# A change to a kernel

A Trainium2 kernel in raw Bass. Each change is traced through the code before it is run; then its result is given, and at the end why.

## The inputs

From the reference program:

~~~python
D_MODEL = 1024
BATCH = 1
SEQ = 2048
DEPTH = 1
MEM_LEN = 256
SB_HEADS = 4
SB_HEAD_DIM = 128
SB_WIDTH = SB_HEADS * SB_HEAD_DIM
Q_BLOCK = 128
POOL_WINDOWS = (2, 4, 8, 16)
POOL_GROUPS = 4
POOL_GROUP_DIM = 128
POOL_WIDTH = POOL_GROUPS * POOL_GROUP_DIM
LRU_BLOCKS = 8
LRU_BLOCK_DIM = 64
LRU_WIDTH = LRU_BLOCKS * LRU_BLOCK_DIM
CONV_WIDTH = 4
LRU_C = 8.0
XA_HEADS = 4
XA_HEAD_DIM = 128
XA_WIDTH = XA_HEADS * XA_HEAD_DIM
N_BRANCH = 4
BRANCH_WIDTH = 512
DN_ALPHA = (2 * DEPTH) ** 0.25
DN_BETA = (8 * DEPTH) ** -0.25
LN_EPS = 1e-5
SPLIT_SIZES = (SB_WIDTH, SB_WIDTH, SB_WIDTH, SB_WIDTH, POOL_WIDTH, POOL_WIDTH, LRU_WIDTH, LRU_WIDTH, XA_WIDTH, XA_WIDTH, N_BRANCH * D_MODEL)
IN_WIDTH = 10 * 512 + N_BRANCH * D_MODEL
kernel_name = 'hybrid_stickbreak_pool_rglru_memxattn'
_drawn_inputs = setup_inputs
def setup_inputs(seed: int = 0) -> dict:
    key = jax.random.key(seed)
    ks = jax.random.split(key, 20)
    f32 = jnp.float32
    nrm = lambda k, shape, fan_in, mult=1.0: jax.random.normal(k, shape, f32) * (fan_in ** -0.5) * mult
    x = jax.random.normal(ks[0], (BATCH, SEQ, D_MODEL), f32)
    mem = jax.random.normal(ks[1], (BATCH, MEM_LEN, D_MODEL), f32)
    w_in = nrm(ks[2], (DEPTH, D_MODEL, IN_WIDTH), D_MODEL)
    w_pool = nrm(ks[3], (DEPTH, POOL_GROUPS, POOL_GROUP_DIM, POOL_GROUP_DIM), POOL_GROUP_DIM)
    pool_scale = 1.0 + 0.02 * jax.random.normal(ks[4], (DEPTH, POOL_WIDTH), f32)
    conv_w = nrm(ks[5], (DEPTH, CONV_WIDTH, LRU_WIDTH), CONV_WIDTH)
    conv_b = 0.01 * jax.random.normal(ks[6], (DEPTH, LRU_WIDTH), f32)
    w_rg = nrm(ks[7], (DEPTH, LRU_BLOCKS, LRU_BLOCK_DIM, LRU_BLOCK_DIM), LRU_BLOCK_DIM)
    b_rg = 0.01 * jax.random.normal(ks[8], (DEPTH, LRU_WIDTH), f32)
    w_ig = nrm(ks[9], (DEPTH, LRU_BLOCKS, LRU_BLOCK_DIM, LRU_BLOCK_DIM), LRU_BLOCK_DIM)
    b_ig = 0.01 * jax.random.normal(ks[10], (DEPTH, LRU_WIDTH), f32)
    a_c = jax.random.uniform(ks[11], (DEPTH, LRU_WIDTH), f32, minval=0.9, maxval=0.999)
    sig = a_c ** (1.0 / LRU_C)
    lru_L = jnp.log(sig) - jnp.log1p(-sig)
    w_mem_kv = nrm(ks[12], (DEPTH, D_MODEL, 2 * XA_WIDTH), D_MODEL)
    w_branch = nrm(ks[13], (DEPTH, N_BRANCH, BRANCH_WIDTH, D_MODEL), BRANCH_WIDTH, DN_BETA)
    w_out = nrm(ks[14], (DEPTH, D_MODEL, D_MODEL), D_MODEL, DN_BETA)
    ln_g = 1.0 + 0.02 * jax.random.normal(ks[15], (DEPTH, D_MODEL), f32)
    ln_b = 0.02 * jax.random.normal(ks[16], (DEPTH, D_MODEL), f32)
    return {'x': x, 'mem': mem, 'w_in': w_in, 'w_pool': w_pool, 'pool_scale': pool_scale,
            'conv_w': conv_w, 'conv_b': conv_b, 'w_rg': w_rg, 'b_rg': b_rg, 'w_ig': w_ig, 'b_ig': b_ig,
            'lru_L': lru_L, 'w_mem_kv': w_mem_kv, 'w_branch': w_branch, 'w_out': w_out,
            'ln_g': ln_g, 'ln_b': ln_b}
def setup_inputs(seed=0):
    import zlib
    import numpy as np
    out = dict(_drawn_inputs(seed))
    spreads = {}
    factors = {'mem': 6.048,
     'pool_scale': 200.0,
     'conv_b': 200.0,
     'b_rg': 200.0,
     'b_ig': 200.0,
     'w_mem_kv': 5.701,
     'ln_g': 23.431,
     'ln_b': 23.421,
     'conv_w': 25.984,
     'w_rg': 64.0,
     'w_ig': 37.592,
     'lru_L': 44.536}
    for name, (base, spread) in spreads.items():
        noise = np.random.default_rng([zlib.crc32(name.encode()), seed]).standard_normal(out[name].shape)
        drawn = base * np.exp(spread * noise) if base else spread * noise
        out[name] = __import__('jax').numpy.asarray(drawn.astype(out[name].dtype))
    for name, factor in factors.items():
        out[name] = (out[name] * factor).astype(out[name].dtype)
    return out
~~~

## The kernel

This version passes the check below. Parts that the changes do not touch are left out, as marked.

~~~python
from contextlib import ExitStack
import concourse.bass as bass
from concourse import mybir
F32 = mybir.dt.float32
F32R = mybir.dt.float32r
ALU = mybir.AluOpType
ACT = mybir.ActivationFunctionType
AX_X = mybir.AxisListType.X
P = 128
SEQ = 2048
D = 1024
MEM = 256
HALVES = 2
T = SEQ // HALVES
C = 512
NC = T // C
KD = D // P
# ... lines 18 to 20 left out
FT = D // P
TB = T // P
SCALE = float(P) ** -0.5
LN_EPS = 1e-5
LRU_C = 8.0
ALPHA = 2.0 ** 0.25
ROWS_UP = 4.0
# ... lines 28 to 46 left out
NU = 14
PLAIN = {B11: (0, 0), B11 + 1: (2, 0), B21: (4, 0), B21 + 1: (6, 0), B22: (4, 1), B22 + 1: (6, 1)}
PLACE = (0, 1, 2, 3, 8, 9, 4, 5, 6, 7, 10, 11, 12, 13)
SUM_ORDER = ((T1, T1 + 1, T3, T2, T4, T3 + 1, T2 + 1, T4 + 1), (T3, T3 + 1, T1, T1 + 1, T2, T2 + 1, T4, T4 + 1))
HI_ORDER = ((0, 1, 2, 3, 4, 10, 6, 5, 11, 7, 8, 9, 12, 13), (4, 5, 0, 1, 10, 11, 2, 3, 6, 7, 8, 9, 12, 13))
LO_ORDER = ((0, 1, 2, 3, 4, 6, 5, 7, 10, 8, 9, 11, 12, 13), (4, 5, 0, 1, 2, 3, 6, 7, 8, 9, 10, 11, 12, 13))
# ... lines 53 to 59 stand in the diff
PROMPT = (4, 5, 8, 9)
def wait_if(engine, semaphore, count):
    if count > 0:
        engine.wait_ge(semaphore, count)
def steps_of(half):
    out = []
# ... lines 66 to 71 left out
STEPS = [steps_of(h) for h in range(HALVES)]
# ... lines 73 to 95 left out
    part = sum(share_of(half, t) for t in range(min(s + 1, NS[half] + TAIL)))
# ... lines 97 to 107 left out
def build(nc, xt, xrow, memt, w8, w4, wgate, wpool, prm, cst, ln_g, ln_b, out):
    with ExitStack() as ctx:
# ... lines 110 to 113 left out
        def sem(name):
            return ctx.enter_context(nc.semaphore(name))
        XBH = [at(f"XBH{b}", 8 * PLACE[b], [2, C], F32R) for b in range(NU)]
        XBL = [at(f"XBL{b}", 8 * PLACE[b] + 4, [2, C], F32R) for b in range(NU)]
        XBS = {b: at(f"XBS{b}", 8 * PLACE[b] + 4, [2, C]) for b in range(NU) if b not in PLAIN}
        RAW = [at(f"RAW{p}", 112 + 4 * p, [KD, P]) for p in range(2)]
        WH1, WHS, WH2 = at("WH1", 120, [KD, P], F32R), at("WHS", 124, [2 * KD, P], F32R), at("WH2", 132, [4, P], F32R)
        WL1, WLS, WL2 = at("WL1", 134, [KD, P], F32R), at("WLS", 138, [2 * KD, P], F32R), at("WL2", 146, [4, P], F32R)
        SR = at("SR", 138, [2 * KD, P])
        R = 148
        RC = R + 71.25
# ... lines 125 to 130 left out
        IDENT = at("IDENT", RC + 1, [P])
        NEVER = at("NEVER", RC + 1.5, [P])
        COUNT = at("COUNT", RC + 2, [len(WINDOWS), HALO])
        PRM = at("PRM", RC + 2.25, [KB, P_ALL])
# ... lines 135 to 138 left out
        SM2 = at("SM2", RC + 2.90625, [64])
        STATS = at("STATS", RC + 3.15625, [TB, 12])
        ST = [at(f"ST{i}", R + 4 * i, [T]) for i in range(3)]
        STL = [at(f"STL{i}", R + 4 * i, [T], F32R) for i in range(3)]
# ... lines 143 to 152 left out
        VC = at("VC", R + 68.0625, [BLOCKS, 2, P], F32R)
        GT = [ST[1], ST[2], ST[0], at("GT3", R + 28, [T])]
        YH = [at(f"YH{h}", R + k, [T], F32R) for h, k in enumerate((40, 32, 36, 44))]
        MB = [at(f"MB{i}", R + 60.25 + 4 * i, [T]) for i in range(2)]
        PS = [at(f"PS{i}", R + 32 + 4.0625 * i, [HALO + T]) for i in range(2)]
        PLH = at("PLH", R + 40.125, [T], F32R)
        PLL = at("PLL", R + 44.125, [T], F32R)
        PU = at("PU", R + 48.25, [HALO + T])
        PG = [at(f"PG{i}", R + 52.3125 + 4 * i, [T]) for i in range(2)]
        WPR = at("WPR", R, [HEADS, P])
        WPH = at("WPH", R + 2, [HEADS, P], F32R)
        WPL = at("WPL", R + 28, [HEADS, P], F32R)
# ... lines 165 to 167 left out
        XC = [at(f"XC{i}", R + 32 + 4 * i, [T]) for i in range(2)]
# ... lines 169 to 171 left out
        WGR = at("WGR", R + 68.25, [P])
        XQH = at("XQH", R + 32, [T], F32R)
        PR = [at(f"PR{c}", R + 36 + 4 * c, [C // P, MEM]) for c in range(NC)]
        PTH = [at(f"PTH{c}", R + k, [MEM // P, C], F32R) for c, k in enumerate((44, 60.25))]
        PTL = [at(f"PTL{c}", R + k, [MEM // P, C], F32R) for c, k in enumerate((0, 64.25))]
        XQL = at("XQL", R + 48, [T], F32R)
        XQR = at("XQR", R + 48, [T])
        AG = [at(f"AG{i}", R + 52 + 4 * i, [T]) for i in range(2)]
        KM = [at(f"KM{i}", R + 68.25 + i, [MEM], F32R) for i in range(2)]
        VM = [at(f"VM{i}", R + k, [MEM // P, P], F32R) for i, k in enumerate((70.25, 28))]
        WO = [[at(f"WO{i}H", 32 * i, [KD, C], F32R), at(f"WO{i}L", 32 * i + 16, [KD, C], F32R)] for i in range(2)]
        MERGED = at("MERGED", 64, [FT, T])
        MH = [at(f"MH{i}", 96 + 4 * i, [KD, P], F32R) for i in range(2)]
        ML = [at(f"ML{i}", 104 + 4 * i, [KD, P], F32R) for i in range(2)]
        LNG = at("LNG", R + 28, [D])
        LNB = at("LNB", R + 16, [D])
        RES = [at(f"RES{i}", R + k, [D]) for i, k in enumerate((20, 64.25, 24))]
        OR = [at(f"OR{i}", k, [KD, P]) for i, k in enumerate((112, 116, 120, 134, 124, 138, 128, 142))]
        XBE = {b: at(f"XBE{b}", R + k, [2, C]) for b, k in ((T3, 0), (T3 + 1, 12), (T1, 4), (T1 + 1, 8))}
        XRAW = [at(f"XRAW{j}", R + 32 + 8 * j, [2, T]) for j in range(KD // 2)]
        CRAW = at("CRAW", 96, [C_ALL])
        MW = at("MW", 32, [MEM_TILES, KD, P])
        MRAW = at("MRAW", R + 8, [KD, MEM])
        KMA = [at(f"KMA{i}", R + 24 + 4 * i, [HEADS, MEM], F32R) for i in range(2)]
        VMA = [at(f"VMA{i}", R + k, [HEADS, MEM // P, P], F32R) for i, k in enumerate((16, 64.25))]
        pk_q = nc.dram_tensor("pk_q", (HALVES, HEADS, P, T), F32).ap()
# ... lines 198 to 203 left out
        def bank(name, n=1):
            return ctx.enter_context(nc.psum_tensor(name, [P, n * C], F32))
        J = [bank(f"J{i}") for i in range(3)]
        ZZ, JX, AO = bank("ZZ", 2), bank("JX"), bank("AO", 2)
        Z0, Z1, ACC, OB = ZZ[:, 0:C], ZZ[:, C:2 * C], AO[:, 0:C], AO[:, C:2 * C]
        ZB, TB_ = [Z0, Z1], [JX, ACC]
# ... lines 210 to 215 stand in the diff
        x_in, t_raw, x_hi, x_lo = [sem(f"x_in{i}") for i in range(KD // 2)], sem("t_raw"), sem("x_hi"), sem("x_lo")
        big_raw = [sem(f"big_raw{k}") for k in range(FT)]
        c_in, c_made, exp_l, small = sem("c_in"), sem("c_made"), sem("exp_l"), sem("small")
        m_in, mw_first = [sem(f"m_in{i}") for i in range(4)], sem("mw_first")
        mv_first, mv_second = sem("mv_first"), sem("mv_second")
        mk_hi, mk_kept = sem("mk_hi"), sem("mk_kept")
        mk_done, mk_free, mv_done, mv_free = sem("mk_done"), sem("mk_free"), sem("mv_done"), sem("mv_free")
        q_kept, k_kept, y_kept = sem("q_kept"), sem("k_kept"), sem("y_kept")
        v_kept = [sem("v_hi_kept"), sem("v_lo_kept")]
        k_hi, k_lo, q_in, q_hi, q_lo = sem("k_hi"), sem("k_lo"), sem("q_in"), sem("q_hi"), sem("q_lo")
        k_in, v_in = [sem(f"k_in{i}") for i in range(2)], sem("v_in")
        y_back = sem("y_back")
        v_tr, v_hi, v_blk = sem("v_tr"), sem("v_hi"), sem("v_blk")
        z_done, z_masked, share_done = sem("z_done"), sem("z_masked"), sem("share_done")
        scan_done, w_done, ones_made = sem("scan_done"), sem("w_done"), sem("ones_made")
        wt_done, wt_hi, wt_lo, pv_done = sem("wt_done"), sem("wt_hi"), sem("wt_lo"), sem("pv_done")
        sig, sil, y_f, y_hi, y_lo = sem("sig"), sem("sil"), sem("y_f"), sem("y_hi"), sem("y_lo")
        b_raw, b_hi, b_lo = [sem(f"b_raw{i}") for i in range(2)], sem("b_hi"), sem("b_lo")
        branch_done, gate_sig, mu_done, merged = sem("branch_done"), sem("gate_sig"), sem("mu_done"), sem("merged")
        m_kept, mb_in, m_back = [sem(f"m_kept{i}") for i in range(2)], [sem(f"mb_in{i}") for i in range(2)], sem("m_back")
        pw_in, pw_hi, pw_lo = sem("pw_in"), sem("pw_hi"), sem("pw_lo")
        pl_f, pl_hi, pl_lo, mix_done = sem("pl_f"), sem("pl_hi"), sem("pl_lo"), sem("mix_done")
        gw_in, xc_act, xc_f = sem("gw_in"), sem("xc_act"), sem("xc_f")
        gates_done, l_sig, l_act = sem("gates_done"), sem("l_sig"), sem("l_act")
        r_in, i_in, l_in = sem("r_in"), sem("i_in"), sem("l_in")
        l_var, l_root, l_scan = sem("l_var"), sem("l_root"), sem("l_scan")
        km_back, vm_back, xq_hi, xq_lo = sem("km_back"), sem("vm_back"), sem("xq_hi"), sem("xq_lo")
        sc_done, pt_hi, mx_done, ex_done = sem("sc_done"), sem("pt_hi"), sem("mx_done"), sem("ex_done")
        nm_done, tr_done, pt_done, xo_done = sem("nm_done"), sem("tr_done"), sem("pt_done"), sem("xo_done")
# ... lines 245 to 254 stand in the diff
        S_END = [first_step(half, HEADS) for half in range(HALVES)]
        G_END = [first_group(half, HEADS) for half in range(HALVES)]
        def y_count(half, n, h=KB):
            return half * NB * KB * NC + (n * KB + h) * NC
        def f_count(half, n, f=FT):
            return (half * NB + n) * FT + f
        def add_count(half, n, f=FT):
# ... lines 262 to 294 left out
        def _(sp):
# ... lines 296 to 334 left out
            def load_v(half, h, i):
                n, k = first_group(half, h) + i, STEPS[half][BLOCKS * i][1]
                if i == 0:
                    for kept in v_kept:
                        sp.wait_ge(kept, 16 * (half * HEADS + h + 1))
                    if h == 0:
                        wait_if(sp, o_out[1], 16 * 3 * half)
# ... lines 342 to 412 left out
            def order_gates(half, h):
# ... lines 414 to 421 left out
                lower, upper = slice(0, P // 2), slice(P // 2, P)
# ... lines 423 to 495 left out
            def load_memory(i):
                s = slice(i * KD // 4, (i + 1) * KD // 4)
                sp.dma_start(MRAW[:, s], memt[:, s]).then_inc(m_in[i], 16)
            def load_first(part, made):
                s = slice(part * KD // 2, (part + 1) * KD // 2)
                sp.dma_start(MW[:, 0, s].rearrange("p k n -> p (k n)"), w8[0, :, part * D // 2:(part + 1) * D // 2]
# ... lines 502 to 515 left out
            for part, made in enumerate((mv_first, mv_second)):
                s = slice(part * KD // 2, (part + 1) * KD // 2)
                for k in range(HEADS, MEM_TILES):
                    sp.dma_start(MW[:, k, s].rearrange("p k n -> p (k n)"), w8[k, :, part * D // 2:(part + 1) * D // 2]
# ... lines 520 to 525 left out
            for i in range(2):
                sp.dma_start(km_keep[i], KMA[i][:].rearrange("p h m -> p (h m)").bitcast(F32)).then_inc(mk_kept, 16)
            def keep_memory_values():
                sp.wait_ge(mv_free, MEM // P)
                for i in range(2):
                    sp.dma_start(vm_keep[i], VMA[i][:].rearrange("p h m d -> p (h m d)").bitcast(F32)).then_inc(mk_kept, 16)
            def store_rows(half, t):
# ... lines 533 to 539 stand in the diff
                pair(g0)
                def first_keys():
                    sp.wait_ge(mk_kept, 64)
                    sp.wait_ge(x_lo, NU * (half + 1))
                    for i in range(2):
                        load_k(half, 0, i)
# ... lines 546 to 563 left out
                sp.dma_start(LNB[:], ln_b.rearrange("(o d) -> o d", o=1).partition_broadcast(P)).then_inc(ln_in, 16)
                def load_res(t):
                    r = half * TB + t
                    sp.dma_start(RES[t % 3][:], xrow[r * P:(r + 1) * P, :]).then_inc(xr_in[t % 3], 16)
# ... lines 568 to 572 left out
                if half + 1 < HALVES:
# ... lines 574 to 579 left out
                for t in range(TB - 2 if half + 1 < HALVES else TB):
                    if t == TB - 3 and half + 1 < HALVES:
                        for p in range(2):
                            load_w(g0 + PAIRS + 1, p)
                    store_rows(half, t)
                    if t + 3 < TB:
# ... lines 586 to 592 stand in the diff
                (wh, wl), (xh, xl) = w, x
                nc.tensor.matmul(to, wh, xh, start=first, stop=True, skip_group_check=True)
                nc.tensor.matmul(to, wh, xl, start=False, stop=True, skip_group_check=True)
                return nc.tensor.matmul(to, wl, xh, start=False, stop=True, skip_group_check=True)
            def block_product(to, w, w0, b, first, ks):
                for k in ks:
                    mm = pass3(to[:], (w[0][:, w0 + k, :], w[1][:, w0 + k, :]), (XBH[b][:, k, :], XBL[b][:, k, :]),
                               first and k == 0)
                return mm
            ONE, SUMMED, TWO = (WH1, WL1), (WHS, WLS), (WH2, WL2)
            def piece(g, i, ks=(0, 1)):
# ... lines 604 to 609 left out
                elif i == 0:
# ... lines 611 to 614 left out
                    if l == 0 and half:
                        pe.wait_ge(row_free, 2 * TB * (half - 1) + 11)
# ... lines 617 to 636 left out
                mm = block_product(to, w, w0 + i % 2 * 2, i, i in (0, 2, 4, 12), ks)
                if ks[-1] == 0:
                    return
                if i % 2:
                    mm.then_inc(pr_done, 1)
                if l < 2 * HEADS and l % 2 and i in (10, 12):
                    turn(g, 0 if i == 10 else 1)
            def turn(g, part):
# ... lines 645 to 650 left out
                for j in range(4):
                    mm = nc.tensor.transpose(c[:, j * P:(j + 1) * P], v[:, (4 * part + j) * P:(4 * part + j + 1) * P],
                                             IDENT[:])
                mm.then_inc(v_tr, 1)
# ... lines 655 to 659 left out
            for h in range(HEADS):
                pe.wait_ge(big_raw[h] if h else mw_first, 16)
                for k in range(KD):
                    if h == 0 and k % 2 == 0:
                        pe.wait_ge(m_in[k // 2], 16)
                    if h == 0 and k == KD // 2:
                        pe.wait_ge(big_raw[0], 16)
                    mm = nc.tensor.matmul(KBANK[h][:, 0:MEM], MW[:, h, k, :], MRAW[:, k, :], start=k == 0,
                                          stop=k == KD - 1)
                mm.then_inc(mk_done, 1)
            def memory_all_values(m, ks):
                to = BR[0][m][:].rearrange("p (h d) -> p h d", h=HEADS)
                for k in ks:
                    if m == 0 and k in (0, KD // 2):
                        pe.wait_ge(mv_second if k else mv_first, 16 * HEADS)
                    mm = nc.tensor.matmul(to, MRAW[:, k, m * P:(m + 1) * P], MW[:, HEADS:, k, :], start=k == 0,
                                          stop=k == KD - 1)
                if ks.stop == KD:
                    mm.then_inc(mv_done, 1)
            def scores(half, h, s):
# ... lines 680 to 682 left out
                if s == 0:
# ... lines 684 to 686 left out
                    wait_if(pe, row_free, 2 * TB * half)
# ... lines 688 to 690 left out
                q = slice(c * C + j * P, c * C + (j + 1) * P)
                pass3(ZB[gs % 2][:, 0:C - a], (QH[:, q], QL[:, q]), (KC[n % 2][:, 0, a:C], KC[n % 2][:, 1, a:C]), True
                      ).then_inc(z_done, 1)
            def turned(half, h, s):
# ... lines 695 to 699 left out
                for b in range(n // P):
                    w = REST[:, j, n - P * (b + 1):n - P * b]
                    mm = nc.tensor.transpose(TB_[gs % 2][:, b * P:(b + 1) * P], w, IDENT[:])
                mm.then_inc(wt_done, 1)
            def values(half, h, i):
# ... lines 705 to 711 left out
                for b in range(blocks):
                    q = P if diag and b == j + 1 else 0
                    mm = pass3(OB[:, j * P + q:j * P + HALF], (VC[:, BLOCKS - 1 - b, 0, :], VC[:, BLOCKS - 1 - b, 1, :]),
                               (WTH[:, gp % 2, b, q:HALF], WTL[:, gp % 2, b, q:HALF]), diag and j == 0 and b == 0)
                mm.then_inc(pv_done, 1)
# ... lines 717 to 732 left out
            def branch(half, n, i):
                for p in range(2):
# ... lines 735 to 737 left out
                    for k in range(KB):
                        if f == 0:
                            pe.wait_ge(y_lo, (half * NB + n) * KB + k + 1)
                        for m, (w, y) in enumerate(((BH, YH), (BH, YL), (BL, YH))):
                            for c in range(NC):
                                mm = nc.tensor.matmul(BR[p][c][:], w[p][:, k, :], y[k][:, c * C:(c + 1) * C],
                                                      start=(k == 0 and m == 0), stop=(k == KB - 1 and m == 2))
                    mm.then_inc(branch_done, 1)
# ... lines 746 to 753 left out
            def mixing(half, h):
# ... lines 755 to 758 left out
                for c in range(NC):
                    s = slice(c * C, (c + 1) * C)
                    mm = pass3([Z0, Z1][c][:], (WPH[:, h, :], WPL[:, h, :]), (PLH[:, s], PLL[:, s]), True)
                mm.then_inc(mix_done, 1)
            def gates(half, h):
# ... lines 764 to 769 left out
                for c in range(NC):
                    for b in range(2):
                        rows = slice(b * P // 2, (b + 1) * P // 2)
                        mm = nc.tensor.matmul(BR[b][c][:], WGR[rows, :], XC[h % 2][rows, c * C:(c + 1) * C], start=True,
                                              stop=True)
                        if c:
                            mm.then_inc(gates_done, 1)
            def memory_scores(half, h):
# ... lines 778 to 783 left out
                for c in range(NC):
                    if c:
                        wait_if(pe, y_f, y_count(half, 3, h))
                    for t in range(C // P):
                        q = slice(c * C + t * P, c * C + (t + 1) * P)
                        to = BR[c][t // 2][:, (t % 2) * MEM:(t % 2 + 1) * MEM]
                        mm = pass3(to, (XQH[:, q], XQL[:, q]), (KM[0][:], KM[1][:]), True)
                        if t % 2:
                            mm.then_inc(sc_done, 1)
            def memory_turned(half, h):
                hh = half * HEADS + h
                for c in range(NC):
                    pe.wait_ge(nm_done, 4 * (NC * hh + c + 1))
                    for m in range(MEM // P):
                        for t in range(C // P):
                            mm = nc.tensor.transpose(BR[c][m][:, t * P:(t + 1) * P], PR[c][:, t, m * P:(m + 1) * P],
                                                     IDENT[:])
                        mm.then_inc(tr_done, 1)
            def memory_values(half, h):
# ... lines 803 to 805 left out
                for c in range(NC):
                    for m in range(MEM // P):
                        mm = pass3(BR[1][c][:], (VM[0][:, m, :], VM[1][:, m, :]), (PTH[c][:, m, :], PTL[c][:, m, :]), m == 0)
                    mm.then_inc(xo_done, 1)
            for half in range(HALVES):
                g0 = half * PAIRS
                pair(g0, {} if half else {2: lambda: memory_all_values(0, range(2)),
                                          4: lambda: (memory_all_values(0, range(2, KD)), memory_all_values(1, range(KD)),
# ... lines 814 to 829 left out
                def part_of(t, part, ks):
                    to = ROWS[(2 * t + part) % 8]
                    for k in ks:
                        mm = pass3(to[:], (MH[t % 2][:, k, :], ML[t % 2][:, k, :]), (WO[part][0][:, k, :],
                                                                                   WO[part][1][:, k, :]), k == 0)
                    return mm
                for t in range(TB - 2):
                    r = half * 2 * TB + 2 * t
                    if t == 0:
# ... lines 839 to 841 left out
                        for part in range(2):
                            pe.wait_ge(wo_dve, half * 6 + 4 * part + 2)
                            part_of(0, part, range(6))
                        pe.wait_ge(mt_lod, half * 3 + 2)
                        for part in range(2):
                            part_of(0, part, (6, 7)).then_inc(row_done, 1)
                        continue
                    if t == 1:
                        pe.wait_ge(mt_lod, half * 3 + 3)
                    else:
                        pe.wait_ge(mt_lop, half * 6 + t - 1)
                    for part in range(2):
                        if t == 2:
                            pe.wait_ge(mu_done, f_count(half, NB - 1))
# ... lines 856 to 867 stand in the diff
                act.add_instruction(mybir.InstLoadActFuncSet(
                    name=nc.get_next_instruction_name(), engine=mybir.EngineType.Activation,
                    act_func_set_id=number))
            def first_tile(g):
                if g > GLAST:
                    return
# ... lines 874 to 876 left out
            def sums_of(g, second):
                act.wait_ge(s_raw, 4 * g + (4 if second else 2))
                wait_if(act, pr_done, PRODUCTS * (g - 1) + (6 if second else 4))
                k = slice(8, 16) if second else slice(0, 8)
# ... lines 881 to 986 left out
            def split_keys(g):
# ... lines 988 to 991 left out
                elif half and h:
                    act.wait_ge(o_ready, TB * half)
# ... lines 994 to 1003 left out
            def unit_hi(half, u):
                raw, hi, lo = unit(half, u)
# ... lines 1006 to 1011 left out
                if u in PLAIN:
# ... lines 1013 to 1017 left out
                    else:
                        act.wait_ge(row_done, 2 * TB * half - (2 if u in (B11, B11 + 1) else 0))
                elif half:
                    if u in (T3, T3 + 1):
                        act.wait_ge(mt_lop, 6 * half)
                    elif u not in (T4, T4 + 1):
                        act.wait_ge(row_done, 2 * TB * half - (2 if u in (T1, T1 + 1) else 0))
                nc.scalar.copy(hi, raw).then_inc(x_hi, 1)
# ... lines 1026 to 1050 left out
            def shares(half, h, s):
# ... lines 1052 to 1061 left out
                if h == 0 and s < 2:
                    wait_if(act, o_ready, TB * half)
# ... lines 1064 to 1072 left out
            def load_queries(half, h):
                act.wait_ge(q_kept, 16 * (half * HEADS + h + 1))
                wait_if(act, z_done, first_step(half, h))
                if h == 0:
                    act.wait_ge(x_lo, NU * (half + 1))
                    act.wait_ge(mk_kept, 64)
                    wait_if(act, o_out[2], 16 * 2 * half)
                act.dma_start(QR[:], pk_q[half, h]).then_inc(q_in, 16)
            def split_queries(half, h):
                act.wait_ge(q_in, 16 * (half * HEADS + h + 1))
                if h == 0:
                    wait_if(act, o_out[0], 16 * 3 * half)
# ... lines 1085 to 1128 left out
            def split_out(half, k):
                act.wait_ge(big_raw[k], 16 * (half + (2 if k < HEADS else 1)))
                act.wait_ge(pr_done, PRODUCTS * PAIRS * (half + 1))
                nc.scalar.copy(WO[k // 4][0][:, :, (k % 4) * P:(k % 4 + 1) * P], OR[k][:]).then_inc(wo_hi, 1)
# ... lines 1133 to 1254 left out
            for half in range(HALVES):
# ... lines 1256 to 1301 left out
                def split_rows(t, ks):
# ... lines 1303 to 1306 left out
                    if t >= 2:
                        act.wait_ge(row_done, 2 * (half * TB + t - 1))
                    nc.scalar.copy(MH[t % 2][:, ks, :], MERGED[:, ks, t * P:(t + 1) * P]).then_inc(mt_hi, 1)
                def deviation(half, t):
                    act.wait_ge(var_done, half * TB + t + 1)
                    ln = LN[t % 2]
                    nc.scalar.activation(ln[:, L_STD:L_STD + 1], ln[:, L_VAR:L_VAR + 1], ACT.Sqrt).then_inc(std_done, 1)
                def scale_last():
                    act.wait_ge(inv_done, HALVES * TB)
                    t = TB - 1
                    upper = RES[t % 3][:, LAST:D]
                    nc.scalar.mul(upper, upper, LN[t % 2][:, L_INV:L_INV + 1]).then_inc(scaled, 1)
# ... lines 1319 to 1343 left out
        def _(dve):
            chain = [0]
            def link(ins):
                chain[0] += 1
                ins.then_inc(small, 1)
                dve.wait_ge(small, chain[0])
            V_ = nc.vector
            def unit_lo(half, u):
                raw, hi, lo = unit(half, u)
                dve.wait_ge(x_hi, NU * half + HI_ORDER[half].index(u) + 1)
                if u not in PLAIN:
# ... lines 1355 to 1359 left out
                    elif half and u not in (T4, T4 + 1):
                        dve.wait_ge(row_done, 2 * TB * half - (2 if u in (T1, T1 + 1) else 0))
                V_.tensor_tensor(lo, raw, hi.bitcast(F32), ALU.subtract).then_inc(x_lo, 1)
            def x_sum(half, u):
# ... lines 1364 to 1369 left out
                if half:
# ... lines 1371 to 1374 left out
                    else:
                        dve.wait_ge(row_done, 2 * TB * half)
# ... lines 1377 to 1383 left out
            def summed(g, j):
# ... lines 1385 to 1390 left out
                V_.tensor_tensor(d, bank[:], d, ALU.add).then_inc(ad_done, 1)
            def turned(g, part):
# ... lines 1393 to 1396 left out
                hi, lo = places(g // PAIRS, STL)[2], places(g // PAIRS, STL)[1]
# ... lines 1398 to 1443 left out
            def silu(half, n, h, raw):
                dve.wait_ge(sig, (half * NB + n) * KB + h + 1)
                y = Y[h if n else 2 + h % 2][:]
                V_.scalar_tensor_tensor(y, y, 1.0, raw, ALU.add, ALU.mult).then_inc(sil, 1)
# ... lines 1448 to 1451 left out
            def first_sums(second):
                a11, a12, a21, a22 = RAW[0][:, 0:4], RAW[0][:, 4:8], RAW[1][:, 0:4], RAW[1][:, 4:8]
                if not second:
                    dve.wait_ge(w_raw[1], 16)
                    V_.tensor_tensor(SR[:, 0:4], a21, a22, ALU.add).then_inc(s_raw, 1)
# ... lines 1457 to 1485 left out
            L = PRM[:, :, P_NSP]
# ... lines 1487 to 1489 left out
            def decay_rates():
# ... lines 1491 to 1498 left out
                for k in range(17, 0, -2):
                    link(V_.tensor_tensor(acc, acc, u, ALU.mult))
                    link(V_.tensor_scalar(acc, acc, 1.0 / k, None, ALU.add))
                link(V_.tensor_tensor(acc, acc, t, ALU.mult))
                link(V_.tensor_scalar(acc, acc, -2.0 * LRU_C, None, ALU.mult))
                link(V_.tensor_scalar(e, L, 0.0, LRU_C, ALU.min, ALU.mult))
                link(V_.tensor_tensor(PRM[:, :, P_NSP], acc, e, ALU.add))
                link(V_.tensor_scalar(PRM[:, :, P_NSPH], PRM[:, :, P_NSP], 0.5, None, ALU.mult))
                link(V_.tensor_scalar(PRM[:, :, P_BR:P_BI + 1], PRM[:, :, P_BR:P_BI + 1], 0.5, None, ALU.mult))
                link(V_.memset(HSTATE[:], 0.0))
            def masked(half, h, s):
# ... lines 1510 to 1513 left out
                V_.tensor_tensor(z, z, NEVER[:], ALU.add).then_inc(z_masked, 1)
            def remainder(half, h, s):
# ... lines 1516 to 1522 left out
                V_.tensor_tensor_scan(REST[:, j, 0:n + 1], KEEP[:, gs % 2, 0:n + 1], ZB[gs % 2][:, 0:1].broadcast_to([P, n + 1]),
                                      1.0 if diag else REST[:, j, before:before + 1], ALU.mult, ALU.bypass
                                      ).then_inc(scan_done, 1)
            def turned_lo(half, h, s):
                gs = first_step(half, h) + s
                c, k, j, a, diag, end = STEPS[half][s]
                n, p, q = j + 1 if diag else BLOCKS, gs // 2 % 2, slice(j % 2 * P, (j % 2 + 1) * P)
                if h == 0 and s < 2:
                    wait_if(dve, o_out[1], 16 * 3 * half)
# ... lines 1532 to 1535 left out
            def output(half, h, c):
# ... lines 1537 to 1539 left out
                V_.tensor_tensor(y, OB[:], y, ALU.mult).then_inc(y_f, 1)
            def rest_queries(half, h):
                dve.wait_ge(q_hi, half * HEADS + h + 1)
                V_.scalar_tensor_tensor(QL[:], QR[:], SCALE, QH[:].bitcast(F32), ALU.mult, ALU.subtract
# ... lines 1544 to 1568 left out
            def gated(half, n, f):
# ... lines 1570 to 1573 left out
                for c in range(NC):
                    s = slice(c * C, (c + 1) * C)
                    to = GT[f % 4][:, s] if n else MB[f % 2][:, s]
                    mm = V_.scalar_tensor_tensor(to, GT[f % 4][:, s], 1.0, BR[f % 2][c][:], ALU.add, ALU.mult)
                mm.then_inc(mu_done, 1)
            def add(half, n, f):
# ... lines 1580 to 1585 left out
                V_.tensor_tensor(to, MB[f % 2][:], GT[f % 4][:], ALU.add).then_inc(merged, 1)
# ... lines 1587 to 1590 left out
            def merge(half, n, after={}):
# ... lines 1592 to 1602 left out
                for i in range(2, 4):
                    for f in (2 * i - 4, 2 * i - 3):
                        gated(half, n, f)
                        add(half, n, f)
                    pair(g0 + i)
                if n < NB - 1:
                    for f in range(4, 8):
                        gated(half, n, f)
                        add(half, n, f)
# ... lines 1612 to 1620 left out
                add(half, n, 6)
                rest_rows(half, 0, slice(0, 6), 1)
                rest_out(half, 7)
                gated(half, n, 7)
                add(half, n, 7)
            def rest_out(half, k):
                s = slice((k % 4) * P, (k % 4 + 1) * P)
                hi, lo = (w[:, :, s] for w in WO[k // 4])
                dve.wait_ge(wo_hi, FT * half + k + 1)
                V_.tensor_tensor(lo, OR[k][:], hi.bitcast(F32), ALU.subtract).then_inc(wo_dve, 1)
            def windows(half, h, levels):
                hh, g = half * HEADS + h, half * PAIRS + POOL0 + h
                if 0 in levels:
                    dve.wait_ge(ad_done, 4 * g + 2)
                    if half:
                        link(V_.tensor_copy(PU[:, 0:HALO], PHALO[:, h, :]))
                    else:
                        if h == 0:
                            link(V_.memset(PU[:, 0:HALO], 0.0))
                        link(V_.tensor_copy(PHALO[:, h, :], PU[:, T:]))
                    wait_if(dve, pl_lo, hh)
                for m in levels:
                    if m <= h:
                        cur, nxt, lo, sh = PS[(m + 1) % 2] if m else PU, PS[m % 2], (2 << m) - 1, 1 << m
                        link(V_.tensor_tensor(nxt[:, lo:], cur[:, lo:], cur[:, lo - sh:HALO + T - sh], ALU.add))
            def differences(half, h):
                cur, dst = PS[h % 2], PS[POOL_OUT[h]]
                if half == 0:
                    link(V_.tensor_tensor(SM2[:, 0:HALO], cur[:, HALO:2 * HALO], COUNT[:, h, :], ALU.mult))
                    link(V_.tensor_tensor(dst[:, HALO:2 * HALO], SM2[:, 0:HALO], PU[:, HALO:2 * HALO], ALU.subtract))
                a = 2 * HALO if half == 0 else HALO
                V_.scalar_tensor_tensor(dst[:, a:], cur[:, a:], 1.0 / WINDOWS[h], PU[:, a:], ALU.mult,
                                        ALU.subtract).then_inc(pl_f, 1)
            def mixed(half, h):
                dve.wait_ge(mix_done, half * HEADS + h + 1)
                dve.wait_ge(sil, (half * NB + 1) * KB + h + 1)
                for c in range(NC):
                    y = Y[h][:, c * C:(c + 1) * C]
                    V_.scalar_tensor_tensor(y, [Z0, Z1][c][:], PRM[:, h, P_SCALE:P_SCALE + 1], y, ALU.mult, ALU.mult
                                            ).then_inc(y_f, 1)
            def convolve(half, h):
                xc, LU = XC[h % 2], LU_[h % 2]
                dve.wait_ge(xc_act, 3 * (half * HEADS + h) + 3)
                for j in range(1, TAPS):
# ... lines 1665 to 1668 left out
                    mm = V_.scalar_tensor_tensor(xc[:] if last else ZZ[:], LU[:, 1 + j:1 + j + T], PRM[:, h, j:j + 1], ZZ[:],
                                                 ALU.mult, ALU.add)
                    if not last:
                        link(mm)
                mm.then_inc(xc_f, 1)
            def variance(half, h):
# ... lines 1675 to 1677 left out
                V_.scalar_tensor_tensor(r, r, 1.0, AO[:], ALU.add, ALU.mult).then_inc(l_var, 1)
            def input_gate(half, h):
# ... lines 1680 to 1682 left out
                V_.scalar_tensor_tensor(LI[h][:], LI[h][:], 1.0, XC[h % 2][:], ALU.add, ALU.mult).then_inc(l_in, 1)
            def recur(half, h):
# ... lines 1685 to 1688 left out
                link(V_.scalar_tensor_tensor(r, r, 0.5 * ROOT_DOWN, LI[h][:], ALU.mult, ALU.mult))
                link(V_.tensor_copy(SM2[:, 0:1], HSTATE[:, h:h + 1]))
                link(V_.tensor_tensor_scan(LT[:], LA[:], r, SM2[:, 0:1], ALU.mult, ALU.add))
                V_.tensor_copy(HSTATE[:, h:h + 1], LT[:, T - 1:T]).then_inc(l_scan, 1)
                dve.wait_ge(l_scan, hh + 1)
            def recurred(half, h):
                dve.wait_ge(sil, (half * NB + 2) * KB + h + 1)
                for c in range(NC):
                    s = slice(c * C, (c + 1) * C)
                    V_.tensor_tensor(Y[h][:, s], LT[:, s], Y[h][:, s], ALU.mult).then_inc(y_f, 1)
# ... lines 1699 to 1707 left out
            def memory_norm(half, h):
                hh = half * HEADS + h
                for c in range(NC):
                    m = 16 * c
                    dve.wait_ge(ex_done, 4 * (NC * hh + c + 1))
                    link(V_.reciprocal(SM[:, m + 12:m + 16], SM[:, m + 8:m + 12]))
                    for t in range(C // P):
                        V_.tensor_scalar(PR[c][:, t, :], PR[c][:, t, :], SM[:, m + 12 + t:m + 13 + t], None,
                                         ALU.mult).then_inc(nm_done, 1)
            def memory_queries(half, h):
                dve.wait_ge(xq_hi, half * HEADS + h + 1)
                V_.scalar_tensor_tensor(XQL[:], XQR[:], SCALE, XQH[:].bitcast(F32), ALU.mult, ALU.subtract
# ... lines 1720 to 1730 left out
            def memory_output(half, h):
                hh = half * HEADS + h
                for c in range(NC):
# ... lines 1734 to 1736 left out
                    V_.tensor_tensor(y, BR[1][c][:], y, ALU.mult).then_inc(y_f, 1)
            def rest_rows(half, t, ks, count):
# ... lines 1739 to 1741 left out
                V_.tensor_tensor(ML[t][:, ks, :], MERGED[:, ks, t * P:(t + 1) * P], MH[t][:, ks, :].bitcast(F32),
                                 ALU.subtract).then_inc(mt_lod, 1)
            def residual(half, t, part):
                n, s = half * 2 * TB + row_number(t, part) + 1, slice(part * C, (part + 1) * C)
                dve.wait_ge(xr_in[t % 3], 16 * (half * (3, 3, 2)[t % 3] + t // 3 + 1))
                dve.wait_ge(row_done, n)
                V_.scalar_tensor_tensor(RES[t % 3][:, s], RES[t % 3][:, s], ROWS_UP * ALPHA, ROWS[(2 * t + part) % 8][:],
                                        ALU.mult, ALU.add).then_inc(row_free, 1)
                dve.wait_ge(row_free, n)
                V_.bn_stats(STATS[:, t, 6 * part:6 * part + 6], RES[t % 3][:, s]).then_inc(stat_done, 1)
            def spread(half, t):
                ln = LN[t % 2]
                dve.wait_ge(stat_done, half * 2 * TB + row_number(t, 1) + 1)
                link(V_.bn_aggr(ln[:, L_MEAN:L_VAR + 1], STATS[:, t, :].rearrange("p (c k) -> p c k", c=2)))
                V_.tensor_scalar(ln[:, L_VAR:L_VAR + 1], ln[:, L_VAR:L_VAR + 1], ROWS_UP ** 2 * LN_EPS, None, ALU.add
                                 ).then_inc(var_done, 1)
            def centred(half, t):
                ln = LN[t % 2]
                dve.wait_ge(ln_in, 32 * (half + 1))
                link(V_.scalar_tensor_tensor(RES[t % 3][:], RES[t % 3][:], ln[:, L_MEAN:L_MEAN + 1], LNG[:],
# ... lines 1762 to 1773 stand in the diff
                    unit_lo(half, 6)
                    unit_lo(half, 7)
                    for u in SUM_ORDER[half][6:]:
                        x_sum(half, u)
                    pair(g0, {1: lambda: [unit_lo(half, u) for u in (8, 9)],
                              5: lambda: [unit_lo(half, u) for u in (10, 11, 12, 13)],
                              13: lambda: (residual(half - 1, TB - 2, 1), spread(half - 1, TB - 2),
                                           centred(half - 1, TB - 2), normed(half - 1, TB - 2))})
                    pair(g0 + 1, {3: lambda: (residual(half - 1, TB - 1, 1), spread(half - 1, TB - 1)),
                                  10: lambda: centred(half - 1, TB - 1), 12: lambda: normed(half - 1, TB - 1)})
# ... lines 1784 to 1832 left out
                rest_rows(half, 0, slice(6, 8), 2)
                rest_rows(half, 1, slice(0, 8), 3)
                for t in range(TB - 2):
                    for part in range(2):
                        residual(half, t, part)
                    spread(half, t)
                    centred(half, t)
                    normed(half, t)
                    if t in (3, 4, 5) and half + 1 < HALVES:
                        for e in range(2):
                            x_sum(half + 1, (T3, T1, T2)[t - 3] + e)
                if half + 1 < HALVES:
                    for u in (4, 5, 0, 1, 2, 3):
                        unit_lo(half + 1, u)
# ... lines 1847 to 1857 stand in the diff
            def rest_of_first(g, parts=(0, 1)):
                pool.wait_ge(w_hi, 4 * g + 1)
                pool.wait_ge(a_lo, g)
                k = slice(parts[0] * 4, parts[-1] * 4 + 4)
                low = G_.tensor_tensor(WL1[:, k, :], RAW[0][:, k, :], WH1[:, k, :].bitcast(F32), ALU.subtract)
                if parts[-1]:
                    low.then_inc(a_lo, 1)
            def sum_raw(g, j):
                a11, a12, a21, a22 = RAW[0][:, 0:4], RAW[0][:, 4:8], RAW[1][:, 0:4], RAW[1][:, 4:8]
                a, b, op = ((a21, a22, ALU.add), (SR[:, 0:4], a11, ALU.subtract), (a12, SR[:, 4:8], ALU.subtract),
# ... lines 1868 to 1872 left out
            def rest_of_sums(g, second, parts=(0, 1)):
# ... lines 1874 to 1876 left out
                for part in parts:
                    k = slice(8 * second + 4 * part, 8 * second + 4 * part + 4)
# ... lines 1879 to 1917 left out
            def weights(half, h, s):
# ... lines 1919 to 1924 left out
                G_.tensor_tensor(w, w, SHARE[gs % 2][:, 0:n], ALU.mult).then_inc(w_done, 1)
# ... lines 1926 to 1940 left out
            def add(half, f):
# ... lines 1942 to 1944 left out
                G_.tensor_tensor(MERGED[:, f, :], MB[f % 2][:], GT[f % 4][:], ALU.add).then_inc(merged, 1)
            def merge(half, n, after={}):
# ... lines 1947 to 1962 left out
                if n == NB - 1:
                    add(half, 4)
                rest_b(half, n, 7)
                if n == NB - 1:
                    rest_out(half, 3)
                    add(half, 5)
# ... lines 1969 to 1974 left out
            def rest_out(half, k):
                s = slice((k % 4) * P, (k % 4 + 1) * P)
                hi, lo = (w[:, :, s] for w in WO[k // 4])
                pool.wait_ge(wo_hi, FT * half + k + 1)
                G_.tensor_tensor(lo, OR[k][:], hi.bitcast(F32), ALU.subtract).then_inc(wo_pool, 1)
            def rest_rows(half, t):
                pool.wait_ge(mt_hi, half * (TB + 1) + t + 2)
                G_.tensor_tensor(ML[t % 2][:], MERGED[:, :, t * P:(t + 1) * P], MH[t % 2][:].bitcast(F32),
                                 ALU.subtract).then_inc(mt_lop, 1)
            def finish_last():
                pool.wait_ge(scaled, 1)
                r = RES[(TB - 1) % 3][:, LAST:D]
                G_.tensor_tensor(r, r, LNB[:, LAST:D], ALU.add).then_inc(o_rest, 1)
            for half in range(HALVES):
# ... lines 1989 to 2003 left out
                for t in range(2, TB):
                    rest_rows(half, t)
                    if half + 1 == HALVES:
# ... lines 2007 to 2018 left out
                if half + 1 == HALVES:
# ... lines 2020 to 2022 left out
def kernel(**inputs):
# ... lines 2024 to 2028 left out
    w_in = _tiles(np, a["w_in"][0], D, a["w_in"].shape[2])
# ... lines 2030 to 2035 left out
    w8 = np.concatenate([_tiles(np, a["w_mem_kv"][0], D, 2 * HEADS * P), w_in[order],
                         _tiles(np, a["w_out"][0], D, D)])
    w4 = np.concatenate([_tiles(np, a["w_branch"][0, n], KB * P, D) for n in range(NB)])
    xt = x.reshape(HALVES, T, KD, P).transpose(0, 3, 2, 1)
    memt = a["mem"][0].reshape(MEM, KD, P).transpose(2, 1, 0)
# ... lines 2041 to 2063 left out
    out = nc.dram_tensor("out", (SEQ, D), F32, kind="ExternalOutput").ap()
    build(nc, *args, out)
    r = run_bass_kernel_spmd(nc, [arrays], core_ids=[0])
    return r.results[0]["out"].reshape(1, SEQ, D)
~~~

## The check

Each version is built for the chip and then run in the instruction-level simulator with its race detector on. The run must end, and the outputs must be finite and agree with the reference within bounds. A version can fail by a data race, a semaphore race, a deadlock, NaN or inf, wrong values, a read of memory that it has not written, or a refusal by the build. The simulator fills memory that was never written with NaN and refuses most reads of bytes that still belong to an earlier tile.

## Change 1, to the kernel above

~~~diff
--- before.py
+++ after.py
@@ -53,7 +53,7 @@
 BLOCKS = C // P
 HALF = C // 2
 KEPT = 4
-LAST = 768
+LAST, QUARTER = 896, D // 4
 TURN, TAIL = 3, 5
 LEAD = ((4, 4, 4, 4), (4, 2, 2, 2))
 AHEAD, BESIDE = 6, 3
@@ -210,6 +210,7 @@
         BR = [[Z0, Z1], [ACC, OB]]
         KBANK = [ACC, OB, JX, J[2]]
         ROWS = J + [JX, Z0, Z1, ACC, OB]
+        LAST_ROWS = [ROWS[7], ROWS[0]]
         w_raw, w_hi, s_raw = [sem(f"w_raw{i}") for i in range(2)], sem("w_hi"), sem("s_raw")
         a_lo, s_lo, t_lo = sem("a_lo"), sem("s_lo"), sem("t_lo")
         pr_done, cp_done, ad_done = sem("pr_done"), sem("cp_done"), sem("ad_done")
@@ -245,10 +246,11 @@
         wo_hi = sem("wo_hi")
         wo_dve, wo_pool = sem("wo_dve"), sem("wo_pool")
         mt_hi, mt_lod, mt_lop = sem("mt_hi"), sem("mt_lod"), sem("mt_lop")
-        row_done, row_free, stat_done = sem("row_done"), sem("row_free"), sem("stat_done")
+        row_part, row_done, row_free, stat_done = sem("row_part"), sem("row_done"), sem("row_free"), sem("stat_done")
         xr_in, ln_in, var_done, std_done = [sem(f"xr_in{i}") for i in range(3)], sem("ln_in"), sem("var_done"), sem("std_done")
         inv_done, scaled, o_ready, o_rest = sem("inv_done"), sem("scaled"), sem("o_ready"), sem("o_rest")
         o_out = [sem(f"o_out{i}") for i in range(3)]
+        LAST_STATS = SM2[:, 0:24]
         LN = [SM2[:, 32 + 8 * i:40 + 8 * i] for i in range(2)]
         L_MEAN, L_VAR, L_STD, L_INV = 0, 1, 2, 3
         GLAST = HALVES * PAIRS - 1
@@ -533,7 +535,11 @@
                 r = half * TB + t
                 sp.wait_ge(o_ready, r + 1)
                 if r == HALVES * TB - 1:
+                    sp.dma_start(out[r * P:(r + 1) * P, 0:C], RES[t % 3][:, 0:C]).then_inc(o_out[t % 3], 16)
+                    sp.wait_ge(o_ready, r + 2)
                     sp.wait_ge(o_rest, 1)
+                    sp.dma_start(out[r * P:(r + 1) * P, C:D], RES[t % 3][:, C:D]).then_inc(o_out[t % 3], 16)
+                    return
                 sp.dma_start(out[r * P:(r + 1) * P, :], RES[t % 3][:]).then_inc(o_out[t % 3], 16)
             for half in range(HALVES):
                 g0 = half * PAIRS
@@ -586,7 +592,7 @@
                         sp.wait_ge(o_out[t % 3], 16 * (half * (3, 3, 2)[t % 3] + t // 3 + 1))
                         load_res(t + 3)
             for s in range(3):
-                sp.wait_ge(o_out[s], 16 * HALVES * (3, 3, 2)[s])
+                sp.wait_ge(o_out[s], 16 * (HALVES * (3, 3, 2)[s] + (s == (TB - 1) % 3)))
         @block.tensor
         def _(pe):
             def pass3(to, w, x, first):
@@ -856,12 +862,23 @@
                         if t >= 4:
                             pe.wait_ge(row_free, r + part - 7)
                         part_of(t, part, range(KD)).then_inc(row_done, 1)
+                def last_quarter(e):
+                    s, (hi, lo) = slice(e * QUARTER, (e + 1) * QUARTER), WO[1]
+                    for k in range(KD):
+                        mm = pass3(LAST_ROWS[e][:, 0:QUARTER], (MH[(TB - 1) % 2][:, k, :], ML[(TB - 1) % 2][:, k, :]),
+                                   (hi[:, k, s], lo[:, k, s]), k == 0)
+                    return mm
                 for part in range(2):
                     for t in (TB - 2, TB - 1):
                         if part == 0:
                             pe.wait_ge(mt_lop, half * 6 + t - 1)
                         pe.wait_ge(row_free, half * 2 * TB + 2 * t + part - 7)
-                        part_of(t, part, range(KD)).then_inc(row_done, 1)
+                        if half + 1 == HALVES and part and t == TB - 1:
+                            last_quarter(0).then_inc(row_part, 1)
+                            pe.wait_ge(row_free, half * 2 * TB + 9)
+                            last_quarter(1).then_inc(row_done, 1)
+                        else:
+                            part_of(t, part, range(KD)).then_inc(row_done, 1)
         @block.scalar
         def _(act):
             def table(number):
@@ -1762,12 +1779,11 @@
                                              ALU.subtract, ALU.mult))
             def normed(half, t):
                 r, ln = half * TB + t, LN[t % 2]
-                n = LAST if r == HALVES * TB - 1 else D
                 dve.wait_ge(std_done, r + 1)
                 V_.reciprocal(ln[:, L_INV:L_INV + 1], ln[:, L_STD:L_STD + 1]).then_inc(inv_done, 1)
                 dve.wait_ge(inv_done, r + 1)
-                V_.scalar_tensor_tensor(RES[t % 3][:, 0:n], RES[t % 3][:, 0:n], ln[:, L_INV:L_INV + 1], LNB[:, 0:n],
-                                        ALU.mult, ALU.add).then_inc(o_ready, 1)
+                V_.scalar_tensor_tensor(RES[t % 3][:], RES[t % 3][:], ln[:, L_INV:L_INV + 1], LNB[:], ALU.mult, ALU.add
+                                        ).then_inc(o_ready, 1)
             for half in range(HALVES):
                 g0 = half * PAIRS
                 if half:
@@ -1847,11 +1863,33 @@
                 residual(half, TB - 2, 0)
                 residual(half, TB - 1, 0)
                 if half + 1 == HALVES:
-                    for t in (TB - 2, TB - 1):
-                        residual(half, t, 1)
-                        spread(half, t)
-                        centred(half, t)
-                        normed(half, t)
+                    t = TB - 2
+                    residual(half, t, 1)
+                    spread(half, t)
+                    centred(half, t)
+                    normed(half, t)
+                    t, r, ln = TB - 1, HALVES * TB - 1, LN[(TB - 1) % 2]
+                    for e in range(2):
+                        link(V_.bn_stats(LAST_STATS[:, 6 * e:6 * e + 6], RES[t % 3][:, e * QUARTER:(e + 1) * QUARTER]))
+                    for e in range(2):
+                        if e:
+                            dve.wait_ge(row_done, HALVES * 2 * TB)
+                        else:
+                            dve.wait_ge(row_part, 1)
+                        s = slice(C + e * QUARTER, C + (e + 1) * QUARTER)
+                        link(V_.scalar_tensor_tensor(RES[t % 3][:, s], RES[t % 3][:, s], ROWS_UP * ALPHA,
+                                                     LAST_ROWS[e][:, 0:QUARTER], ALU.mult, ALU.add))
+                        link(V_.bn_stats(LAST_STATS[:, 12 + 6 * e:18 + 6 * e], RES[t % 3][:, s]))
+                    link(V_.bn_aggr(ln[:, L_MEAN:L_VAR + 1], LAST_STATS.rearrange("p (c k) -> p c k", c=4)))
+                    V_.tensor_scalar(ln[:, L_VAR:L_VAR + 1], ln[:, L_VAR:L_VAR + 1], ROWS_UP ** 2 * LN_EPS, None, ALU.add
+                                     ).then_inc(var_done, 1)
+                    centred(half, t)
+                    dve.wait_ge(std_done, r + 1)
+                    V_.reciprocal(ln[:, L_INV:L_INV + 1], ln[:, L_STD:L_STD + 1]).then_inc(inv_done, 1)
+                    dve.wait_ge(inv_done, r + 1)
+                    for s in (slice(0, C), slice(C, LAST)):
+                        V_.scalar_tensor_tensor(RES[t % 3][:, s], RES[t % 3][:, s], ln[:, L_INV:L_INV + 1], LNB[:, s],
+                                                ALU.mult, ALU.add).then_inc(o_ready, 1)
         @block.gpsimd
         def _(pool):
             G_ = nc.gpsimd
~~~

### Trace

1. Hunks in order.
 - `LAST` 768 becomes 896, and `QUARTER` = 256.
 - `LAST_ROWS = [ROWS[7], ROWS[0]]`, that is banks OB and J[0].
 - New semaphore `row_part`.
 - `LAST_STATS = SM2[:, 0:24]`.
 - `store_rows` splits the last row into columns 0:512 and 512:1024, with an extra `o_ready` wait.
 - The final `o_out` waits gain 16 for slot 1.
 - PE: `last_quarter` replaces `part_of(7, 1)` in half 1.
 - `normed` always covers D.
 - DVE: an inline tail for t=7 replaces `residual`, `spread` and `normed`.

2. PE tail, half 1, TB=8. The order is (6,0), (7,0), (6,1), (7,1), which are rows 12, 13, 14, 15 by completion. Their banks are `ROWS[(2*t+part) % 8]` = 4, 6, 5, 7. Does quarter 0 overwrite live data in OB? The previous user is row 7 (t=3, part 1). The wait is `half * 2 * TB + 2 * t + part - 7` = 16+15-7 = 24, which is 16 frees from half 0 and 8 from half 1, so row 7 has been read. DVE increments `row_free` on the residual instruction itself, in row order.

3. Is J[0] free for quarter 1? Its users are row 0 and row 8 (t=4, part 0); rows 9 to 15 use banks 1, 2, 3, 4, 6, 5, 7. The ninth free of half 1 gives 25, and `pe.wait_ge(row_free, half * 2 * TB + 9)` asks for exactly 25. DVE reaches row 8 without needing anything from row 15, so no cycle forms here.

4. Do two engines meet in one bank? While PE writes OB, DVE may still be in rows 12 to 14, banks 4, 6, 5. While PE writes J[0], DVE reads OB after `dve.wait_ge(row_part, 1)`, whose increment sits on the last matmul of quarter 0. J[0] is read only after `row_done` 32. The banks stay distinct in each overlap.

5. Matmul operands. `hi[:, k, s]` with s = 0:256 or 256:512 lies inside WO[1]'s [KD, 512], which holds output columns 512:1024. The output is 256 fp32 of one bank. `k == 0` sets start on the first pass only, and the two quarters are in different banks, so one start cannot clear the other's bits. MH[1] and ML[1] for t=7 were awaited through `mt_lop` at part 0 (6+7-1 = 12), earlier on the same queue.

6. Counts of `row_done`. Rows (6,0), (7,0), (6,1) give 29, 30, 31, and quarter 1 gives 32. `residual(half, 6, 1)` needs 16+14+1 = 31 if `row_number` numbers in that order, and PE reaches it before row 15. The new wait is `HALVES * 2 * TB` = 32, met only by quarter 1. `row_part` has one increment and one wait.

7. Removed increments. Row 15 no longer raises `row_free` or `stat_done` in half 1, so they end at 31. Printed waits on `row_free` in half 1 reach 25 at most, and the `stat_done` wait for t=7 leaves with `spread`. No printed waiter is stranded.

8. DVE first loop. `bn_stats` reads RES[1] columns 0:256 and 256:512. The writer is `residual(half, 7, 0)`, which ends with `dve.wait_ge(row_free, n)` after its write, and that precedes this read in program order. Its input from DRAM was covered by the same call's `xr_in[1]` wait, and that load brings all 1024 columns, so the upper half is loaded too.

9. LAST_STATS bytes. SM2 has 64 floats; 0:24 is clear of LN at 32:48, and STATS starts 0.25 KiB after SM2, which SM2 fills exactly. Earlier printed users of SM2 0:16 are `differences` and `recur`, both DVE. In `recur` the scan that reads SM2[:, 0:1] is linked. In `differences` the reader carries no wait of its own, but it runs only in half 0, and later linked DVE instructions follow it in strict FIFO. Users in omitted lines cannot be checked.

10. DVE second loop. e=0 covers s = 512:768 with OB and writes stats 12:18; e=1 covers 768:1024 with J[0] and stats 18:24. Each `scalar_tensor_tensor` has one PSUM tensor input, which is legal. `link` places a wait after every write before `bn_stats` reads it, so the same-engine read-after-write hazard that the Trainium skill's VectorE page warns about is covered. Each stats chunk counts 256 elements, so the four groups have equal weight; `(c k)` with c=4 yields 6 per group, with every group written before the linked `bn_aggr`.

11. Variance and scale. `bn_aggr` is linked, then `tensor_scalar` raises `var_done` to 16, and ACT's `deviation` takes 16 and raises `std_done`. `centred` reads the mean already written and ends linked. The reciprocal comes after `std_done` 16 and raises `inv_done` to 16, then DVE waits on it. The constants `ROWS_UP * ALPHA` and `ROWS_UP ** 2 * LN_EPS` match `residual` and `spread`.

12. Does ACT collide with DVE in RES[1]? `scale_last` waits `inv_done` 16, issued after the linked `centred`, and touches 896:1024. DVE writes 0:512 and 512:896. Pool adds LNB on 896:1024 after `scaled`. Together these cover all 1024 columns once, without overlap.

13. Stores. `o_ready` holds 15 after row 14. The first slice makes it 16 and the second 17. SP waits r+1 = 16, then sends 0:512, which nobody writes afterwards. It then waits r+2 = 17 and `o_rest` 1 before sending 512:1024. Both waits have single, ordered increments. Other printed `o_ready` waits are at 8 at most in half 1.

14. `o_out[1]`: three stores in half 0, two in half 1 (t=1, 4), and two pieces make 7, or 112. The final wait is `16 * (2*3 + 1)` = 112. Both pieces share the semaphore, but only the full total is awaited after them. The wait of 80 before `load_res(7)` precedes both.

15. In half 0, `part_of` still runs for row 15, and `normed(half-1, TB-1)` covers D as before, since r=7. The `for part` loop's else branch keeps `row_done` at 16 there. The printed semaphores, `row_part` included, are fewer than the 256 on the core, of which some are reserved.

16. Weighing: no printed line yields a fault. The riskiest new access is quarter 1's write to J[0], a bank that the old last row never used, and `pe.wait_ge(row_free, half * 2 * TB + 9)` closes it at exactly row 8's free. Residual doubt lies in omitted users of SM2 or `LAST`. The forecast is that the version passes.

Verdict before the run: it passes the check (chance of passing: 92 in 100).

### Result

The version passed the check. It also gave the right result on a Trainium2 chip.

## Why change 1 passed

A near version failed with a data race:

~~~text
PsumBankConflict: PSUM bank conflict (core 0): DVE READ(AO) and the earlier PE WRITE(AO) both use PSUM bank 7, partitions 0-31, and nothing orders them: the earlier instruction is PE instruction #10872 and engine DVE is only synchronized with PE instructions through #10848.
Prior Instruction I-14411 :  PE Matmult out=[dt.float32@AO_set+768:[[1024, 128], [1, 256]]] in=[dt.float32r@WO1H_187_set+3840:[[4096, 128], [1, 256]], dt.float32r@ML1_193_set+896:[[1024, 128], [1, 128]]] start_tensor_calc=False stop_tensor_calc=True tile_size=(128, 128) tile_position=(0, 0)  update:S[row_done]++1
[cut]
~~~

From that version to this one:

~~~diff
--- before.py
+++ after.py
@@ -211,4 +211,5 @@
         KBANK = [ACC, OB, JX, J[2]]
         ROWS = J + [JX, Z0, Z1, ACC, OB]
+        LAST_ROWS = [ROWS[7], ROWS[0]]
         w_raw, w_hi, s_raw = [sem(f"w_raw{i}") for i in range(2)], sem("w_hi"), sem("s_raw")
         a_lo, s_lo, t_lo = sem("a_lo"), sem("s_lo"), sem("t_lo")
@@ -865,5 +866,5 @@
                     s, (hi, lo) = slice(e * QUARTER, (e + 1) * QUARTER), WO[1]
                     for k in range(KD):
-                        mm = pass3(ROWS[(2 * TB - 1) % 8][:, s], (MH[(TB - 1) % 2][:, k, :], ML[(TB - 1) % 2][:, k, :]),
+                        mm = pass3(LAST_ROWS[e][:, 0:QUARTER], (MH[(TB - 1) % 2][:, k, :], ML[(TB - 1) % 2][:, k, :]),
                                    (hi[:, k, s], lo[:, k, s]), k == 0)
                     return mm
@@ -875,4 +876,5 @@
                         if half + 1 == HALVES and part and t == TB - 1:
                             last_quarter(0).then_inc(row_part, 1)
+                            pe.wait_ge(row_free, half * 2 * TB + 9)
                             last_quarter(1).then_inc(row_done, 1)
                         else:
@@ -1877,5 +1879,5 @@
                         s = slice(C + e * QUARTER, C + (e + 1) * QUARTER)
                         link(V_.scalar_tensor_tensor(RES[t % 3][:, s], RES[t % 3][:, s], ROWS_UP * ALPHA,
-                                                     ROWS[(2 * t + 1) % 8][:, e * QUARTER:(e + 1) * QUARTER], ALU.mult, ALU.add))
+                                                     LAST_ROWS[e][:, 0:QUARTER], ALU.mult, ALU.add))
                         link(V_.bn_stats(LAST_STATS[:, 12 + 6 * e:18 + 6 * e], RES[t % 3][:, s]))
                     link(V_.bn_aggr(ln[:, L_MEAN:L_VAR + 1], LAST_STATS.rearrange("p (c k) -> p c k", c=4)))
~~~

The easiest place to break is the overlap that the split creates: DVE reads quarter 0 while PE computes quarter 1. In the near version both quarters sat in `ROWS[(2 * TB - 1) % 8]`, which is OB, the upper half of AO. The read of columns 0:256 waited only for `row_part`, while PE wrote columns 256:512 of the same bank.

The message names this pair: the PE write at `AO_set+768` is 512 + 256, the start of quarter 1 in bank 7. The gap from #10848 to #10872 is 24, which equals `KD` times the three matmuls of `pass3`. Those are quarter 1's matmuls, beyond what `row_part` covers.

The deciding rule is that disjoint columns do not separate two engines within one PSUM bank and quadrant. It comes from the message, and the Trainium skill's PSUM page says the same: a different address in the same bank and quadrant still collides, and must be guarded by bank.

`LAST_ROWS = [ROWS[7], ROWS[0]]` puts quarter 1 in J[0]. That bank's last reader is row 8's residual, the ninth free of half 1, so `pe.wait_ge(row_free, half * 2 * TB + 9)` asks for 25 and orders the overwrite. DVE touches J[0] again only after `row_done` reaches 32. The near version on a chip is not run.

The trace in hindsight. The forecast was right. Steps 3 and 4 decided it: separate banks, and J[0] free after row 8.

False steps:
- Step 4, "rows 12 to 14": the wait for 24 allows DVE to be in any of rows 8 to 14, in banks 0 to 6, still clear of OB.
- Step 7, "reach 25 at most": `residual` itself waits on `row_free` up to 31, met by its own increment.
- Step 8, "ends with": `residual` ends with `bn_stats`.
- Step 9, "carries no wait of its own": the reader in `differences` is wrapped in `link`.
- Step 13, "at 8 at most": `store_rows` waits 9 to 15 for earlier rows.

Step 6 leaned on the unprinted `row_number`. Step 9 left omitted users of SM2 open; the pass reports no race there.

To carry over. When a PSUM result is split so that one engine reads the first piece while TensorE writes the next, check that the pieces lie in different banks or different quadrants, and that the borrowed bank's last reader is covered by a wait.
